# A change to a kernel

A Trainium2 kernel in Tile. Each change is traced through the code before it is run; then its result is given, and at the end why.

## The inputs

From the reference program:

~~~python
D_MODEL = 2048
BATCH = 1
SEQ = 512
DEPTH = 1
CHUNK = 64
N_PREV = 8
N_BAND = N_PREV + 1
MEM_LEN = 256
HEAD_DIM = 128
W_A = 512
CONV_WIDTH = 3
H_B = 8
W_B = H_B * HEAD_DIM
H_M = 4
W_M = H_M * HEAD_DIM
N_BRANCH = 3
MAX_REL = 256
EPS = 1e-6
SPLIT_SIZES = (W_A, W_A, W_A, W_A,
               W_B, W_B, W_B, W_B,
               W_M, W_M,
               D_MODEL, D_MODEL, D_MODEL)
N_IN = sum(SPLIT_SIZES)
kernel_name = "hybrid_gated_conv_chunkattn_memory"
_drawn_inputs = setup_inputs
def setup_inputs(seed: int = 0) -> dict:
    key = jax.random.key(seed)
    ks = jax.random.split(key, 20)
    f32 = jnp.float32
    nrm = lambda k, shape, scale: jax.random.normal(k, shape, f32) * scale
    return {
        "x": nrm(ks[0], (BATCH, SEQ, D_MODEL), 1.0),
        "mem": nrm(ks[1], (BATCH, MEM_LEN, D_MODEL), 1.0),
        "norm_g": 1.0 + nrm(ks[2], (DEPTH, D_MODEL), 0.02),
        "w_in": nrm(ks[3], (DEPTH, D_MODEL, N_IN), D_MODEL ** -0.5),
        "b_gate": nrm(ks[4], (DEPTH, N_BRANCH, D_MODEL), 0.02),
        "conv_w": nrm(ks[5], (DEPTH, CONV_WIDTH, W_A), CONV_WIDTH ** -0.5),
        "q_norm_g": 1.0 + nrm(ks[6], (DEPTH, HEAD_DIM), 0.02),
        "k_norm_g": 1.0 + nrm(ks[7], (DEPTH, HEAD_DIM), 0.02),
        "rel_table": nrm(ks[8], (DEPTH, 2 * MAX_REL + 1, H_B), 0.5),
        "mem_norm_g": 1.0 + nrm(ks[9], (DEPTH, D_MODEL), 0.02),
        "w_mem_kv": nrm(ks[10], (DEPTH, D_MODEL, 2 * W_M), D_MODEL ** -0.5),
        "mq_norm_g": 1.0 + nrm(ks[11], (DEPTH, HEAD_DIM), 0.02),
        "mk_norm_g": 1.0 + nrm(ks[12], (DEPTH, HEAD_DIM), 0.02),
        "w_branch_a": nrm(ks[13], (DEPTH, W_A, D_MODEL), W_A ** -0.5),
        "w_branch_b": nrm(ks[14], (DEPTH, W_B, D_MODEL), W_B ** -0.5),
        "w_branch_m": nrm(ks[15], (DEPTH, W_M, D_MODEL), W_M ** -0.5),
        "w_out": nrm(ks[16], (DEPTH, D_MODEL, D_MODEL), (2.0 * DEPTH * D_MODEL) ** -0.5),
    }
def setup_inputs(seed=0):
    import zlib
    import numpy as np
    out = dict(_drawn_inputs(seed))
    spreads = {}
    factors = {'norm_g': 5.846,
     'b_gate': 8.0,
     'q_norm_g': 64.0,
     'k_norm_g': 64.0,
     'rel_table': 35.968,
     'mem_norm_g': 64.0,
     'mq_norm_g': 64.0,
     'mk_norm_g': 64.0}
    for name, (base, spread) in spreads.items():
        noise = np.random.default_rng([zlib.crc32(name.encode()), seed]).standard_normal(out[name].shape)
        drawn = base * np.exp(spread * noise) if base else spread * noise
        out[name] = __import__('jax').numpy.asarray(drawn.astype(out[name].dtype))
    for name, factor in factors.items():
        out[name] = (out[name] * factor).astype(out[name].dtype)
    return out
~~~

## The kernel

This version passes the check below. Parts that the changes do not touch are left out, as marked.

~~~python
import heapq
from contextlib import ExitStack
import numpy as np
import concourse.bass as bass
import concourse.tile as tile
from concourse import mybir
from concourse.masks import make_identity
from concourse._compat import with_exitstack
F32 = mybir.dt.float32
F32R = mybir.dt.float32r
AF = mybir.ActivationFunctionType
ALU = mybir.AluOpType
AX = mybir.AxisListType
PSUM = bass.MemoryType.PSUM
P = 128
D = 2048
S = 512
MEM = 256
NK = D // P
NT = S // P
NMT = MEM // P
DH = 128
HB = 8
HM = 4
KB = 2
EPS = 1e-6
NEG = -1.0e30
ZLEN = 639
A_B, A_C, A_X, A_Z = 0, 512, 1024, 1536
C_Q, C_K, C_V, C_BZ = 2048, 3072, 4096, 5120
C_MQ, C_MZ = 6144, 6656
G_A, G_B, G_M = 7168, 9216, 11264
class Engine:
    def __init__(self, tc, engine):
        self.tc, self.engine, self.last = tc, engine, None
    def __getattr__(self, op):
        def call(*args, **kwargs):
            ins = getattr(self.engine, op)(*args, **kwargs)
            if self.last is not None:
                dep = mybir.DependencyInfo(mybir.DependencyClass.NoSync, mybir.DependencyReason.DATA)
                self.tc.add_manual_dep(ins.ins, self.last, dep, reason="in order")
            self.last = ins.ins.name
            return ins
        return call
class Step:
    def __init__(self, mm, split=None):
        self.mm, self.split = mm, split
        self.loads, self.adds, self.post = [], [], []
@with_exitstack
def trunk_layer(ctx: ExitStack, tc, x, mem, gx, gm, w_in, w_kv, bg, cw, hg, relz, w_a, w_b, w_m, w_o, out):
    nc = tc.nc
    PE, ACT, DVE = Engine(tc, nc.tensor), Engine(tc, nc.scalar), Engine(tc, nc.vector)
# ... lines 53 to 62 stand in the diff
    ident = cst.tile([P, P], F32, name="ident")
    make_identity(nc, ident)
    mhalf = cst.tile([P, 8], F32, name="mhalf")
    DVE.memset(mhalf, -0.5)
    gm_sb = cst.tile([P, NK], F32, name="gm_sb")
    gx_sb = cst.tile([P, NK], F32, name="gx_sb")
# ... lines 69 to 80 stand in the diff
        return psp.tile(list(shape), F32, tag="ps", name=name)
    steps, later, todo, at = [], [], [], {}
    clock, seq, budget = [0], [0], [0.0]
    LOAD, SPLIT, TASK = 6, 2, 1.35
    def after(n, fn):
        seq[0] += 1
        heapq.heappush(later, (clock[0] + n, seq[0], fn))
    def at_step(i, fn):
        at.setdefault(i, []).append(fn)
    def task(cost, fn):
        todo.append((cost, fn))
    def run_steps():
        for i in range(-LOAD, len(steps)):
            clock[0] = i
            if i + LOAD < len(steps):
                for fn in steps[i + LOAD].loads:
                    fn()
# ... lines 98 to 123 left out
    def rstd_of(ss, n, scale, name, r=None):
# ... lines 125 to 142 left out
        DVE.tensor_reduce(ss, ss4, axis=AX.X, op=ALU.add)
        return rstd_of(ss, 1, 1.0 / D, name, r)
    def split(hi, lo, f):
        ACT.copy(hi, f)
        DVE.tensor_tensor(lo, f, hi.bitcast(F32), op=ALU.subtract)
# ... lines 148 to 152 left out
    def load(src, name):
        raw = raw_tile(f"raw_{name}")
        SP.dma_start(raw, src.rearrange("(k p) n -> p k n", p=P))
        return raw
    def products(banks, w, acts, first, last, cont=False):
        whi, wlo = w
        for kk in range(KB):
            for t, ps in enumerate(banks):
                hi, lo = acts(kk, t)
                for i, (l, r) in enumerate(((hi, whi), (hi, wlo), (lo, whi))):
                    PE.matmul(ps, l, r[:, kk, :], start=first and kk == 0 and i == 0,
                              stop=last and kk == KB - 1 and i == 2, skip_group_check=cont)
    def slab(name, src, nk, act, nt, done):
        state = {}
        n = nk // KB
        for c in range(n):
            def do_load(c=c):
                state["raw", c] = load(src[c * KB * P:(c + 1) * KB * P, :], f"{name}_{c}")
            def do_split(c=c):
                state["w", c] = split_w(state["raw", c], f"{name}_{c}")
            def mm(c=c):
                if c == 0:
                    state["ps"] = [bank(f"ps_{name}_{t}") for t in range(nt)]
                products(state["ps"], state["w", c], lambda kk, t: act(c * KB + kk, t), c == 0, c == n - 1)
            st = Step(mm, do_split)
            st.loads.append(do_load)
            if c == n - 1:
                st.post.append(lambda: [done(t, state["ps"][t]) for t in range(nt)])
# ... lines 181 to 187 stand in the diff
        def loader(b, kh, nh, c):
# ... lines 189 to 200 stand in the diff
            if p == "P1":
                if bias is None:
                    cs["a"] = cs["b"] = new("pa")
                    for t in range(2):
                        ACT.copy(cs["a"][t], b[t])
                else:
                    cs["a"], cs["b"] = new("pa"), new("pb")
                    for t in range(2):
                        DVE.tensor_tensor(cs["a"][t], b[t], bias_of(0), op=ALU.add)
                        DVE.tensor_tensor(cs["b"][t], b[t], bias_of(1), op=ALU.add)
            if p == "P5":
                cs["f"] = new("pf")
                for t in range(2):
                    DVE.tensor_tensor(cs["f"][t], b[t], cs["b"][t], op=ALU.add)
            if p == "P6":
                cs["e"] = new("pe") if bias is None else cs["b"]
                for t in range(2):
# ... lines 218 to 222 left out
            if p == "P7":
                for t in range(2):
                    DVE.tensor_tensor(cs["f"][t], b[t], cs["f"][t], op=ALU.add)
                done(1, 2, cs["f"])
            if p == "P2":
                cs["g"] = new("pg")
                for t in range(2):
                    DVE.tensor_tensor(cs["g"][t], b[t], cs["a"][t], op=ALU.add)
                done(0, 0, cs["g"])
            if p == "P4":
                for t in range(2):
                    DVE.tensor_tensor(cs["a"][t], b[t], cs["a"][t], op=ALU.add)
                done(0, 2, cs["a"])
        for p in ORDER:
            for c in range(n):
                def do_split(p=p, c=c):
                    st8["w", p, c] = split_w(raw[source[p], c], f"{name}_{p}_{c}")
                def mm(p=p, c=c):
                    k = key[p]
# ... lines 242 to 248 stand in the diff
                    products(ps[k], st8["w", p, c], acts, opens and c == 0, c == n - 1, not opens)
                st = Step(mm, do_split)
                if c == n - 1:
                    st.post.append(lambda p=p: evac(p))
                steps.append(st)
        for c in range(n):
            steps[s0 + c].loads.append(loader("11", 0, 0, c))
# ... lines 256 to 275 stand in the diff
            piece(mraw[t], mem, t, j)
    first_loads(0)
    def mem_piece(t, k4):
        if not mT:
            for i in range(2):
                mT.append(slot(4 + i, f"mT{i}", (P, 8, MEM)))
        pt = bank(f"pt_mem{t}_{k4}", (P, 4, P))
        for j in range(4):
            PE.transpose(pt[:, j, :], mraw[t][:, k4, j * P:(j + 1) * P], ident)
        j = (k4 % 2) * 4
        DVE.tensor_tensor(mT[k4 // 2][:, j:j + 4, t * P:(t + 1) * P], pt,
                          gm_sb[:, 4 * k4:4 * k4 + 4].unsqueeze(2).broadcast_to([P, 4, P]), op=ALU.mult)
    def mem_rstd(t):
        row_rstd(squares(mraw[t], f"mem{t}"), f"mem{t}", rm[t])
    def heads_out(name, cells, t0, gcol, dst):
        st = {}
        n = len(cells)
        def sq(i, h2):
            if "ss" not in st:
                st["ss"] = sml.tile([P, 8], F32, tag="ss8", name=f"ss_{name}{t0}")
            for h in (2 * h2, 2 * h2 + 1):
                ACT.activation(junk[:, :DH], cells[i][:, h * DH:(h + 1) * DH], AF.Square,
                               accum_out=st["ss"][:, 4 * i + h:4 * i + h + 1])
        def rstd():
            st["r"] = rstd_of(st["ss"][:, :4 * n], 4 * n, 1.0 / DH, f"{name}{t0}")
        def scale(i):
            for h in range(4):
                hs = cells[i][:, h * DH:(h + 1) * DH]
                ACT.mul(hs, hs, st["r"][:, 4 * i + h:4 * i + h + 1])
        def turn(i):
            pt = bank(f"pq_{name}{t0 + i}", (P, 4, P))
            for h in range(4):
                PE.transpose(pt[:, h, :], cells[i][:, h * DH:(h + 1) * DH], ident)
            qt = cell(f"qt_{name}{t0 + i}", (P, 4, P))
            ACT.mul(qt, pt, gcol)
            after(2, lambda: SP.dma_start(dst(t0 + i), qt))
        for i in range(n):
            task(0.9, lambda i=i: sq(i, 0))
            task(0.9, lambda i=i: sq(i, 1))
        task(2.7, rstd)
        for i in range(n):
            task(1.1, lambda i=i: scale(i))
# ... lines 318 to 324 stand in the diff
        for c in range(NK // KB):
            for half in range(2):
                def do_load(c=c, half=half):
                    st["raw", c, half] = load(w_kv[c * KB * P:(c + 1) * KB * P, half * S:(half + 1) * S], f"kv{half}_{c}")
                def mm(c=c, half=half):
                    if c == 0:
                        st["ps"][half] = [bank(f"ps_kv{half}_{t}") for t in range(NMT)]
                    for k in range(c * KB, (c + 1) * KB):
                        for t, ps in enumerate(st["ps"][half]):
                            PE.matmul(ps, mT[k // 8][:, k % 8, t * P:(t + 1) * P], st["raw", c, half][:, k % KB, :],
                                      start=k == 0, stop=k == NK - 1)
                s = Step(mm)
                s.loads.append(do_load)
                if c == NK // KB - 1:
                    def post(half=half):
                        cells = []
                        for t in range(NMT):
                            kv = cell(f"kv{half}_{t}")
# ... lines 343 to 349 stand in the diff
                steps.append(s)
    kv_steps()
    for j in range(1, 4):
        steps[j - 1].loads.append(lambda j=j: first_loads(j))
    steps[2].loads.append(lambda: [SP.dma_start(d, s) for d, s in ((gx_sb, gx), (hg_sb, hg), (cw_sb, cw))])
    for i in range(16):
        steps[3 + i // 2].loads.append(lambda i=i: piece(xraw[i // 4], x, i // 4, i % 4))
    for k4 in range(4):
        at_step((-3, 0, 3, 5)[k4], lambda k4=k4: [mem_piece(t, k4) for t in range(NMT)])
    for t in range(NMT):
        at_step(9 + t, lambda t=t: mem_rstd(t))
    at_step(5, lambda: DVE.tensor_scalar_mul(qg, hg_sb, float(DH) ** -0.5))
    class Blocks:
        def __init__(self, pre, slots, place):
            self.pre, self.slots, self.place, self.at, self.part = pre, slots, place, {}, {}
# ... lines 365 to 371 stand in the diff
                self.part[key] = slot(self.place[key], name, (P, 8, MEM))
            return self.part[key][:, 4 * i:4 * i + 4, :]
        def split(self, b, i, key):
            if b not in self.at:
                self.at[b] = [slot(n, f"{self.pre}{b}_{w}", (P, 8, MEM), F32R)
                              for n, w in zip(self.slots[b], ("hi", "lo"))]
            rows = slice(4 * i, 4 * i + 4)
            split(self.at[b][0][:, rows, :], self.at[b][1][:, rows, :], self.f(key, i))
        def combine(self, d, a, b, op, i):
            DVE.tensor_tensor(self.f(d, i), self.f(a, i), self.f(b, i), op=op)
        def do(self, what, i):
            if what == "s1":
                self.combine("S12", (0, 1), (1, 1), ALU.add, i)
            elif what == "s2":
                self.combine("S12", "S12", (0, 0), ALU.subtract, i)
            elif what == "s4":
                self.combine("S4", (1, 0), "S12", ALU.subtract, i)
            elif what == "s3":
                self.combine((0, 1), (0, 0), (0, 1), ALU.subtract, i)
            else:
                key = {"A11": (0, 0), "S1": "S12", "S2": "S12", "S4": "S4", "S3": (0, 1), "A12": (1, 0), "A22": (1, 1)}
# ... lines 393 to 399 stand in the diff
            if j % 2:
                ACT.mul(xraw[t][:, j, :], xraw[t][:, j, :], r)
            else:
                DVE.tensor_scalar_mul(xraw[t][:, j, :], xraw[t][:, j, :], r)
    def x_turn(t, k4):
        pt = bank(f"pt_x{t}_{k4}", (P, 4, P))
        for j in range(4):
            PE.transpose(pt[:, j, :], xraw[t][:, k4, j * P:(j + 1) * P], ident)
        DVE.tensor_tensor(H.f((k4 // 2, t // 2), k4 % 2)[:, :, (t % 2) * P:(t % 2 + 1) * P], pt,
                          gx_sb[:, 4 * k4:4 * k4 + 4].unsqueeze(2).broadcast_to([P, 4, P]), op=ALU.mult)
    for t in range(NT):
        b = 2 + 2 * t
        at_step(b, lambda t=t: x_norm(t))
        at_step(b + 1, lambda t=t: [x_turn(t, 0), x_turn(t, 1)])
        at_step(b + 2, lambda t=t: [x_turn(t, 2), x_turn(t, 3)])
    for i in range(2):
        for n, what in ((6 + i, "A11"), (8 + i, "A12"), (11, "s1"), (12, "s3"), (13, "S3"), (14, "S1"), (15, "s2"),
                        (16, "s4"), (17 + i, "S4"), (19 + i, "S2"), (22 + i, "A22")):
            at_step(n, lambda i=i, what=what: H.do(what, i))
    def w_pair(src, c0, c1=None):
        cols = (c0, c0 + S if c1 is None else c1)
        def w(kh, nh, c):
# ... lines 422 to 461 stand in the diff
        pt = bank(f"pt_{name}", (P, 4, P))
        for j in range(4):
            PE.transpose(pt[:, j, :], c[:, j * P:(j + 1) * P], ident)
        put(pt)
    def conv():
        for j in range(4):
            u = uT[j // 2][:, j % 2, :]
            y = cell(f"cv{j}")
            ACT.mul(y, u, cw_sb[:, 2, j:j + 1])
            DVE.scalar_tensor_tensor(y[:, 1:], u[:, :S - 1], cw_sb[:, 1, j:j + 1], y[:, 1:], ALU.mult, ALU.add)
            DVE.scalar_tensor_tensor(y[:, 2:], u[:, :S - 2], cw_sb[:, 0, j:j + 1], y[:, 2:], ALU.mult, ALU.add)
# ... lines 473 to 479 stand in the diff
        turned(c, f"u{t}", put)
        if t == NT - 1:
            task(1.5, conv)
    def cx_done(half, t0, cells):
        for i, c in enumerate(cells):
            t = t0 + i
            if half:
                kept["x", t] = c
            else:
                def go(t=t, c=c):
                    DVE.tensor_mul(c, c, kept["x", t])
                    task(0.8, lambda: u_turn(t, c))
                task(0.1, go)
    def w_turn(t, c):
        def put(pt):
            wt = cell(f"wt{t}", (P, 4, P))
            ACT.copy(wt, pt)
            after(2, lambda: SP.dma_start(wt_d[:, :, t * P:(t + 1) * P], wt))
        turned(c, f"w{t}", put)
    def bz_conv_done(half, t0, cells):
        for i, c in enumerate(cells):
            t = t0 + i
            if half:
                kept["z", t] = c
                task(0.7, lambda c=c: silu(c, "az"))
            else:
                def go(t=t, c=c):
                    DVE.tensor_mul(c, c, kept["z", t])
                    task(0.8, lambda: w_turn(t, c))
                task(0.1, go)
    pair("cx", H.left, w_pair(w_in, A_C, A_X), cx_done)
# ... lines 511 to 648 stand in the diff
            ts = slice(t * P, (t + 1) * P)
# ... lines 650 to 656 stand in the diff
        g = {}
        s0 = len(steps)
        def get_g():
# ... lines 660 to 665 stand in the diff
                    mg[n] = slot(M_SLOT[n], f"mg{n}")
                DVE.tensor_tensor(mg[n][:, t, :], ps, g[t], op=ALU.mult)
                return
            DVE.tensor_tensor(g[t], ps, g[t], op=ALU.mult)
            DVE.tensor_tensor(mg[n][:, t, :], mg[n][:, t, :], g[t], op=ALU.add)
# ... lines 671 to 679 stand in the diff
            PE.transpose(pt[:, j, :], mg[n][:, t, j * P:(j + 1) * P], ident)
        ACT.copy(M.f((n // 2, t // 2), n % 2)[:, :, (t % 2) * P:(t % 2 + 1) * P], pt)
    n_c = len(steps)
    for n in range(4):
        branch("a", n, w_a, 4, ("ya",), True, None)
# ... lines 685 to 691 stand in the diff
        at_step(n_o + n, lambda what=what, i=i: M.do(what, i))
    def out_pair(i):
        xs = {}
        def done(half, t0, cells):
            ns = slice((2 * i + half) * S, (2 * i + half + 1) * S)
            for k, c in enumerate(cells):
                ts = slice((t0 + k) * P, (t0 + k + 1) * P)
                xr = xs.pop((half, t0 + k))
                DVE.tensor_tensor(c, c, xr, op=ALU.add)
                SP.dma_start(out[ts, ns], c)
        def get_x(half, t0):
            ns = slice((2 * i + half) * S, (2 * i + half + 1) * S)
            for t in (t0, t0 + 1):
# ... lines 705 to 711 stand in the diff
        out_pair(i)
    run_steps()
def kernel(x, mem, norm_g, w_in, b_gate, conv_w, q_norm_g, k_norm_g, rel_table,
           mem_norm_g, w_mem_kv, mq_norm_g, mk_norm_g, w_branch_a, w_branch_b, w_branch_m, w_out):
    import concourse.bacc as bacc
    from concourse.bass_utils import run_bass_kernel_spmd as run
    def cols(v, n):
        return np.ascontiguousarray(np.asarray(v).reshape(n, P).T)
    rev = np.asarray(rel_table)[0, ::-1, :].T
    relz = np.concatenate([np.repeat(rev[:, :1], 255, axis=1), rev[:, :384]], axis=1)
    ins = {
        "x": np.asarray(x)[0],
        "mem": np.asarray(mem)[0],
        "gx": cols(norm_g, NK),
        "gm": cols(mem_norm_g, NK),
        "w_in": np.asarray(w_in)[0],
        "w_kv": np.asarray(w_mem_kv)[0],
# ... lines 729 to 738 left out
    arrays, args = {}, []
    for name, a in ins.items():
        a = np.ascontiguousarray(a)
        arrays[f"in_{name}"] = a
        args.append(nc.dram_tensor(f"in_{name}", a.shape, mybir.dt.from_np(a.dtype), kind="ExternalInput").ap())
    args.append(nc.dram_tensor("out_y", (S, D), F32, kind="ExternalOutput").ap())
# ... lines 745 to 748 left out
~~~

## The check

Each version is built for the chip and then run in the instruction-level simulator with its race detector on. The run must end, and the outputs must be finite and agree with the reference within bounds. A version can fail by a data race, a semaphore race, a deadlock, NaN or inf, wrong values, a read of memory that it has not written, or a refusal by the build. The simulator fills memory that was never written with NaN and refuses most reads of bytes that still belong to an earlier tile. Tile gives a tile its slot at its first write; tiles of one tag take their slots in the order in which the code first writes them, while other ready work may be reordered; a deadlock over slots is found when the kernel is built. The race detector takes semaphore waits and drains, with what follows from them, as order. Queue order serves between TensorE's matmuls and transposes, except in the row-tile case below; on another engine it does not order a compute instruction's write after an earlier compute instruction's read, whatever the distance. It also counts as data races, when nothing orders them, two engines on one PSUM bank and 32-partition quadrant, reads included; two matmuls from different row tiles of one tiling mode into one bank and quadrant; and two Pool instructions in which different Q7 cores both read or both write the same 16 partitions, the cores being counted from each operand's start partition. A wait on an engine's compute instruction covers its earlier compute instructions. Most reads of SBUF or PSUM bytes last written under another tensor's name are refused, padding included.

## Change 1, to the kernel above

~~~diff
--- before.py
+++ after.py
@@ -53,10 +53,10 @@
     POOL, SP = Engine(tc, nc.gpsimd), Engine(tc, nc.sync)
     cst = ctx.enter_context(tc.tile_pool(name="cst", bufs=1))
     big = ctx.enter_context(tc.tile_pool(name="big", bufs=1))
-    ring = ctx.enter_context(tc.tile_pool(name="ring", bufs=12))
+    ring = ctx.enter_context(tc.tile_pool(name="ring", bufs=10))
     wst = ctx.enter_context(tc.tile_pool(name="wst", bufs=3))
-    cel = ctx.enter_context(tc.tile_pool(name="cel", bufs=12))
-    two = ctx.enter_context(tc.tile_pool(name="two", bufs=2))
+    cel = ctx.enter_context(tc.tile_pool(name="cel", bufs=10))
+    hds = ctx.enter_context(tc.tile_pool(name="hds", bufs=1))
     sml = ctx.enter_context(tc.tile_pool(name="sml", bufs=3))
     psp = ctx.enter_context(tc.tile_pool(name="psp", bufs=8, space=PSUM))
     dram = ctx.enter_context(tc.tile_pool(name="dram", bufs=1, space=bass.MemoryType.DRAM))
@@ -69,12 +69,14 @@
     cw_sb = cst.tile([P, 3, 4], F32, name="cw_sb")
     hg_sb = cst.tile([P, 4], F32, name="hg_sb")
     qg = cst.tile([P, 4], F32, name="qg")
-    junk = cst.tile([P, S], F32, name="junk")
+    junk = cst.tile([P, S], mybir.dt.bfloat16, name="junk")
     rm = [cst.tile([P, 1], F32, name=f"rm{t}") for t in range(NMT)]
     def slot(i, name, shape=(P, 4, S), dtype=F32):
         return big.tile(list(shape), dtype, tag=f"s{i}", name=name)
     def cell(name, shape=(P, S)):
         return cel.tile(list(shape), F32, tag="c", name=name)
+    def wide(name, shape=(P, 2, S)):
+        return hds.tile(list(shape), F32, tag="pp", name=name, bufs=2)
     def raw_tile(name, shape=(P, KB, S)):
         return ring.tile(list(shape), F32, tag="raw", name=name)
     def bank(name, shape=(P, S)):
@@ -181,7 +183,7 @@
             steps.append(st)
     ORDER = ("P1", "P5", "P6", "P3", "P7", "P2", "P4")
     LEFT = {"P1": "A11", "P5": "S1", "P6": "S2", "P3": "S4", "P7": "S3", "P2": "A12", "P4": "A22"}
-    def pair(name, left, w, done, bias=None):
+    def pair(name, left, w, done, bias=None, pool=()):
         n = NK // 2 // KB
         s0 = len(steps)
         raw, ps, cs, st8 = {}, {}, {}, {}
@@ -189,12 +191,13 @@
             def fn():
                 raw[b, c] = load(w(kh, nh, c), f"{name}_{b}{c}")
             return fn
-        def sub(dst, a, b, c):
-            return lambda: DVE.tensor_tensor(raw[dst, c], raw[a, c], raw[b, c], op=ALU.subtract)
+        def sub(what, dst, a, b, c):
+            eng = POOL if what in pool else DVE
+            return lambda: eng.tensor_tensor(raw[dst, c], raw[a, c], raw[b, c], op=ALU.subtract)
         source = {"P1": "11", "P5": "11", "P6": "11", "P3": "22", "P7": "12", "P2": "21", "P4": "21"}
         key = {"P1": "X", "P5": "Z", "P6": "Y", "P3": "Z", "P7": "Y", "P2": "V", "P4": "Y"}
         def bias_of(i):
-            return st8["bias"][:, i, :]
+            return st8["bias"][i]
         def evac(p):
             b = ps[key[p]]
             new = lambda what: [cell(f"{what}_{name}{t}") for t in range(2)]
@@ -242,7 +245,7 @@
                     if k not in ps:
                         ps[k] = [bank(f"ps{k}_{name}_{t}") for t in range(2)]
                     hi, lo = left(LEFT[p])
-                    opens = p in ("P1", "P5", "P6", "P2")
+                    opens = p in ("P1", "P5", "P2", "P6")
                     def acts(kk, t):
                         kt, ts = c * KB + kk, slice(t * P, (t + 1) * P)
                         return hi[:, kt, ts], lo[:, kt, ts]
@@ -256,20 +259,20 @@
             steps[s0 + 1 + c].loads.append(loader("12", 0, 1, c))
             steps[s0 + 7 + c].loads.append(loader("22", 1, 1, c))
             steps[s0 + 19 + c].loads.append(loader("21", 1, 0, c))
-            steps[s0 + c].adds.append(sub("11", "12", "11", c))
-            steps[s0 + 5 + c].adds.append(sub("11", "22", "11", c))
-            steps[s0 + (10, 12, 14, 16)[c]].adds.append(sub("12", "22", "12", c))
-            steps[s0 + (20, 21, 22, 24)[c]].adds.append(sub("21", "21", "11", c))
+            steps[s0 + c].adds.append(sub("T1", "11", "12", "11", c))
+            steps[s0 + 5 + c].adds.append(sub("T2", "11", "22", "11", c))
+            steps[s0 + (10, 12, 14, 16)[c] - (2 if "T3" in pool else 0)].adds.append(sub("T3", "12", "22", "12", c))
+            steps[s0 + (20, 21, 22, 24)[c] - (1 if "T4" in pool else 0)].adds.append(sub("T4", "21", "21", "11", c))
         if bias is not None:
             def load_bias():
                 st8["bias"] = bias()
-            steps[s0].loads.append(load_bias)
-    S_OF = {"A11": (0, 1), "A12": (10, 11), "S3": (2, 3), "S1": (6, 8), "S4": (7, 12), "S2": (4, 5), "A22": (9, 13)}
+            at_step(s0 - 2, load_bias)
+    S_OF = {"A11": (0, 1), "S1": (2, 3), "S2": (4, 5), "S4": (6, 7), "S3": (8, 9), "A12": (10, 11), "A22": (12, 13)}
     def piece(dst, src, t, j):
         SP.dma_start(dst[:, j, :], src[t * P:(t + 1) * P, j * S:(j + 1) * S])
     SP.dma_start(gm_sb, gm)
-    mraw = [slot(2 + t, f"mem{t}") for t in range(NMT)]
-    xraw = [slot((13, 9, 8, 6)[t], f"x{t}") for t in range(NT)]
+    mraw = [slot(8 + t, f"mem{t}") for t in range(NMT)]
+    xraw = [slot((13, 12, 3, 2)[t], f"x{t}") for t in range(NT)]
     mT = []
     def first_loads(j):
         for t in range(NMT):
@@ -318,7 +321,7 @@
         for i in range(n):
             task(1.0, lambda i=i: turn(i))
     mk_d = dram.tile([P, HM, MEM], F32, name="mk_d")
-    mv_d = dram.tile([P, NMT, S], F32, name="mv_d")
+    v_d = dram.tile([P, HB + HM, NT, DH], F32, name="v_d")
     mk_c = []
     def kv_steps():
         st = {"ps": {}}
@@ -343,7 +346,7 @@
                             ACT.mul(kv, st["ps"][half][t], rm[t])
                             cells.append(kv)
                             if half:
-                                after(2, lambda t=t, kv=kv: SP.dma_start(mv_d[:, t, :], kv))
+                                after(2, lambda t=t, kv=kv: SP.dma_start(v_d[:, HB:, t, :], kv.rearrange("p (h d) -> p h d", d=DH)))
                         if not half:
                             heads_out("mk", cells, 0, hg_sb[:, 3:4], lambda t: mk_d[:, :, t * P:(t + 1) * P])
                     s.post.append(post)
@@ -365,7 +368,7 @@
         def f(self, key, i):
             if key == (1, 1):
                 if key not in self.part:
-                    self.part[key] = [two.tile([P, 4, MEM], F32, tag="b", name=f"{self.pre}f_11{j}") for j in range(2)]
+                    self.part[key] = [wide(f"{self.pre}f_11{j}", (P, 4, MEM)) for j in range(2)]
                 return self.part[key][i]
             if key not in self.part:
                 name = self.pre + "f_" + "".join(map(str, key))
@@ -393,7 +396,7 @@
                 self.split(what, i, key[what])
         def left(self, b):
             return self.at[b]
-    H = Blocks("h", S_OF, {(0, 0): 12, (0, 1): 13, (1, 0): 7, "S12": 9, "S4": 13})
+    H = Blocks("h", S_OF, {(0, 0): 7, (0, 1): 13, (1, 0): 6, "S12": 12, "S4": 13})
     def x_norm(t):
         r = row_rstd(squares(xraw[t], f"x{t}"), f"x{t}")
         for j in range(4):
@@ -422,40 +425,42 @@
             r = (kh * NK // 2 + c * KB) * P
             return src[r:r + KB * P, cols[nh]:cols[nh] + S]
         return w
-    q_d = dram.tile([P, HB, S], F32, name="q_d")
-    k_d = dram.tile([P, HB, S], F32, name="k_d")
-    v_d = dram.tile([P, NT, 2 * S], F32, name="v_d")
-    z_d = dram.tile([P, NT, 2 * S], F32, name="z_d")
+    qk_d = dram.tile([P, HB, 2, S], F32, name="qk_d")
     mq_d = dram.tile([P, HM, S], F32, name="mq_d")
-    mz_d = dram.tile([P, NT, S], F32, name="mz_d")
+    z_d = dram.tile([P, HB + HM, NT, DH], F32, name="z_d")
+    yo_d = dram.tile([P, HB + HM, NT, DH], F32, name="yo_d")
     y_d = dram.tile([P, 4, S], F32, name="y_d")
     wt_d = dram.tile([P, 4, S], F32, name="wt_d")
     g_d = [dram.tile([P, NT, D], F32, name=f"g_d{b}") for b in "abm"]
     def spill(dst, cells, t0, n=2):
         for i, c in enumerate(cells):
-            after(n, lambda i=i, c=c: SP.dma_start(dst(t0 + i), c))
-    def qk_done(name, gcol, d):
+            after(n, lambda i=i, c=c: SP.dma_start(dst(t0 + i), by_head(c)))
+    def of_heads(d, h0, t):
+        return d[:, h0:h0 + 4, t, :]
+    def by_head(c):
+        return c.rearrange("p (h d) -> p h d", d=DH)
+    def qk_done(name, gcol, i):
         def done(half, t0, cells):
-            heads_out(f"{name}{half}", cells, t0, gcol, lambda t: d[:, 4 * half:4 * half + 4, t * P:(t + 1) * P])
+            heads_out(f"{name}{half}", cells, t0, gcol, lambda t: qk_d[:, 4 * half:4 * half + 4, i, t * P:(t + 1) * P])
         return done
     def silu(c, name):
         sg = cell(f"sg_{name}")
         ACT.activation(sg, c, AF.Sigmoid)
         DVE.tensor_mul(c, c, sg)
     def v_done(half, t0, cells):
-        spill(lambda t: v_d[:, t, half * S:(half + 1) * S], cells, t0)
+        spill(lambda t: of_heads(v_d, 4 * half, t), cells, t0)
     def silu_out(cells, t0, dst, name):
         for i, c in enumerate(cells):
-            task(0.7, lambda i=i, c=c: [silu(c, name), after(2, lambda: SP.dma_start(dst(t0 + i), c))])
+            task(0.7, lambda i=i, c=c: [silu(c, name), after(2, lambda: SP.dma_start(dst(t0 + i), by_head(c)))])
     def bz_done(half, t0, cells):
-        silu_out(cells, t0, lambda t: z_d[:, t, half * S:(half + 1) * S], "bz")
+        silu_out(cells, t0, lambda t: of_heads(z_d, 4 * half, t), "bz")
     def mqz_done(half, t0, cells):
         if half:
-            silu_out(cells, t0, lambda t: mz_d[:, t, :], "mz")
+            silu_out(cells, t0, lambda t: of_heads(z_d, HB, t), "mz")
         else:
             heads_out("mq", cells, t0, qg[:, 2:3], lambda t: mq_d[:, :, t * P:(t + 1) * P])
-    pair("q", H.left, w_pair(w_in, C_Q), qk_done("q", qg[:, 0:1], q_d))
-    pair("k", H.left, w_pair(w_in, C_K), qk_done("k", hg_sb[:, 1:2], k_d))
+    pair("q", H.left, w_pair(w_in, C_Q), qk_done("q", qg[:, 0:1], 0))
+    pair("k", H.left, w_pair(w_in, C_K), qk_done("k", hg_sb[:, 1:2], 1))
     pair("v", H.left, w_pair(w_in, C_V), v_done)
     kept, uT = {}, []
     def turned(c, name, put):
@@ -473,7 +478,7 @@
             after(3, lambda j=j, y=y: SP.dma_start(y_d[:, j, :], y))
     def u_turn(t, c):
         if not uT:
-            uT.extend(two.tile([P, 2, S], F32, tag="b", name=f"uT{i}") for i in range(2))
+            uT.extend(wide(f"uT{i}") for i in range(2))
         def put(pt):
             for i in range(2):
                 ACT.copy(uT[i][:, :, t * P:(t + 1) * P], pt[:, 2 * i:2 * i + 2, :])
@@ -511,138 +516,124 @@
     pair("bz", H.left, w_pair(w_in, C_BZ), bz_done)
     pair("mqz", H.left, w_pair(w_in, C_MQ), mqz_done)
     pair("az", H.left, w_pair(w_in, A_B, A_Z), bz_conv_done)
+    n_g = len(steps)
     def gate_pair(br, i, gc):
         bi = "abm".index(br)
         def bias():
-            b = two.tile([P, 2, S], F32, tag="b", name=f"bg_{br}{i}")
-            row = bg[bi:bi + 1, i * 2 * S:(i + 1) * 2 * S]
-            SP.dma_start(b, row.broadcast_to([P, 2 * S]).rearrange("p (a n) -> p a n", a=2))
+            b = [cell(f"bg_{br}{i}_{j}") for j in range(2)]
+            for j in range(2):
+                c0 = (2 * i + j) * S
+                SP.dma_start(b[j], bg[bi:bi + 1, c0:c0 + S].broadcast_to([P, S]))
             return b
         def done(half, t0, cells):
             for k, c in enumerate(cells):
-                task(0.7, lambda k=k, c=c: [
-                    ACT.activation(c, c, AF.Sigmoid),
-                    after(1, lambda: SP.dma_start(g_d[bi][:, t0 + k, (2 * i + half) * S:(2 * i + half + 1) * S], c))])
-        pair(f"g{br}{i}", H.left, w_pair(w_in, gc + 2 * S * i), done, bias)
+                after(1, lambda k=k, c=c: SP.dma_start(
+                    g_d[bi][:, t0 + k, (2 * i + half) * S:(2 * i + half + 1) * S], c))
+        pair(f"g{br}{i}", H.left, w_pair(w_in, gc + 2 * S * i), done, bias, ("T3", "T4"))
     for br, gc in (("a", G_A), ("b", G_B), ("m", G_M)):
         for i in range(2):
             gate_pair(br, i, gc)
     n_h = len(steps)
-    att = {}
-    LAG_T, LAG_V = 2, 4
-    def fetch(i, name, src, shape):
-        att[name] = slot(i, name, shape)
-        SP.dma_start(att[name], src)
-    def fetches():
-        for g in range(2):
-            s = 4 * g
-            hs, cs = slice(4 * g, 4 * g + 4), slice(g * S, (g + 1) * S)
-            yield (s, f"q{g}", q_d[:, hs, :], (P, 4, S))
-            yield (s + 1, f"k{g}", k_d[:, hs, :], (P, 4, S))
-            yield (s + 2, f"v{g}", v_d[:, :, cs], (P, NT, S))
-            yield (s + 3, f"z{g}", z_d[:, :, cs], (P, NT, S))
-        yield (8, "mq", mq_d[:, :, :], (P, 4, S))
-        yield (9, "mk", mk_d[:, :, :], (P, 4, MEM))
-        yield (10, "mv", mv_d[:, :, :], (P, NMT, S))
-        yield (11, "mz", mz_d[:, :, :], (P, NT, S))
-    for i, args in enumerate(fetches()):
-        at_step(n_h - 24 + (0, 0, 4, 4, 8, 8, 12, 12, 16, 16, 20, 20)[i], lambda args=args: fetch(*args))
-    def bias_of(h):
-        bias = cell(f"bias{h}")
-        skew = dram.tile([P, ZLEN], F32, tag="skew", name=f"skew{h}", bufs=2)
-        SP.dma_start(skew, relz[h:h + 1, :].broadcast_to([P, ZLEN]))
-        SP.dma_start(bias, bass.AP(tensor=skew.tensor, offset=skew.offset + 127, ap=[[ZLEN - 1, P], [1, S]]))
-        DVE.memset(bias[0:64, S - 64:], NEG)
-        return bias
-    units = [("b", h, t) for h in range(HB) for t in range(NT)] + [("m", h, t) for h in range(HM) for t in range(NT)]
+    units = [(h, t) for h in range(HB + HM) for t in range(NT)]
+    EVERY, LAG_T, LAG_V = 3, 2, 4
+    hd = {}
     live = {}
-    bias_h = {}
-    def operands(kind, h):
-        g, j = h // 4, h % 4
-        if kind == "b":
-            return att[f"q{g}"][:, j, :], att[f"k{g}"][:, j, :], att[f"v{g}"], att[f"z{g}"]
-        return att["mq"][:, j, :], att["mk"][:, j, :], att["mv"], att["mz"]
+    def take_qk(h):
+        qk = hds.tile([P, 2, S], F32, tag="qk", name=f"qk{h}")
+        if h < HB:
+            SP.dma_start(qk, qk_d[:, h, :, :])
+            bias = hds.tile([P, S], F32, tag="bias", name=f"bias{h}")
+            skew = dram.tile([P, ZLEN], F32, tag="skew", name=f"skew{h}", bufs=2)
+            SP.dma_start(skew, relz[h:h + 1, :].broadcast_to([P, ZLEN]))
+            SP.dma_start(bias, bass.AP(tensor=skew.tensor, offset=skew.offset + 127, ap=[[ZLEN - 1, P], [1, S]]))
+            DVE.memset(bias[0:64, S - 64:], NEG)
+            hd["bias", h] = bias
+        else:
+            SP.dma_start(qk[:, 0, :], mq_d[:, h - HB, :])
+            SP.dma_start(qk[:, 1, :MEM], mk_d[:, h - HB, :])
+        hd["qk", h] = qk
+    def take_v(h):
+        n = NT if h < HB else NMT
+        v = hds.tile([P, NT, DH], F32, tag="v", name=f"v{h}")
+        z = hds.tile([P, NT, DH], F32, tag="z", name=f"z{h}", bufs=2)
+        SP.dma_start(v[:, :n, :], v_d[:, h, :n, :])
+        SP.dma_start(z, z_d[:, h, :, :])
+        hd["v", h], hd["z", h] = v, z
     def scores(u):
-        kind, h, t = units[u]
-        n = (t + 1) * P if kind == "b" else MEM
-        qT, kT, _, _ = operands(kind, h)
-        ps = bank(f"psc_{kind}{u}")
-        PE.matmul(ps[:, :n], qT[:, t * P:(t + 1) * P], kT[:, :n], start=True, stop=True)
-        p = cell(f"p_{kind}{u}")
+        h, t = units[u]
+        n = (t + 1) * P if h < HB else MEM
+        qk = hd["qk", h]
+        ps = bank(f"psc{u}")
+        PE.matmul(ps[:, :n], qk[:, 0, t * P:(t + 1) * P], qk[:, 1, :n], start=True, stop=True)
+        pp = wide(f"p{u}")
+        p = pp[:, 0, :n]
         nm = sml.tile([P, 1], F32, tag="nm", name=f"nm{u}")
         rs = sml.tile([P, 1], F32, tag="rs", name=f"rs{u}")
-        if kind == "b":
-            DVE.tensor_tensor_reduce(p[:, :n], ps[:, :n], bias_h[h][:, S - n:], -1.0, 3.0e38, ALU.add, ALU.min, nm)
-            ACT.activation(p[:, :n], p[:, :n], AF.Exp, bias=nm, scale=-1.0, accum_out=rs)
+        if h < HB:
+            DVE.tensor_tensor_reduce(p, ps[:, :n], hd["bias", h][:, S - n:], -1.0, 3.0e38, ALU.add, ALU.min, nm)
+            ACT.activation(p, p, AF.Exp, bias=nm, scale=-1.0, accum_out=rs)
         else:
             DVE.tensor_reduce(nm, ps[:, :n], axis=AX.X, op=ALU.max, negate=True)
-            ACT.activation(p[:, :n], ps[:, :n], AF.Exp, bias=nm, accum_out=rs)
-        live[u] = {"p": p, "rs": rs, "n": n}
+            ACT.activation(p, ps[:, :n], AF.Exp, bias=nm, accum_out=rs)
+        live[u] = (pp, rs, n)
+        if t == NT - 1 and h + 1 < HB + HM:
+            take_qk(h + 1)
     def turn(u):
-        kind, h, t = units[u]
-        L = live[u]
-        ri = sml.tile([P, 1], F32, tag="ri", name=f"ri{u}", bufs=6)
-        DVE.reciprocal(ri, L["rs"])
-        pt = bank(f"ptp_{kind}{u}")
-        for kt in range(L["n"] // P):
-            PE.transpose(pt[:, kt * P:(kt + 1) * P], L["p"][:, kt * P:(kt + 1) * P], ident)
-        pT = cell(f"pT_{kind}{u}")
-        ACT.copy(pT[:, :L["n"]], pt[:, :L["n"]])
-        L.update(ri=ri, pT=pT)
+        pp, rs, n = live[u]
+        pt = bank(f"ptp{u}")
+        for kt in range(n // P):
+            PE.transpose(pt[:, kt * P:(kt + 1) * P], pp[:, 0, kt * P:(kt + 1) * P], ident)
+        DVE.reciprocal(rs, rs)
+        ACT.copy(pp[:, 1, :n], pt[:, :n])
     def values(u):
-        kind, h, t = units[u]
-        L, j = live.pop(u), h % 4
-        _, _, v, z = operands(kind, h)
-        js, nt = slice(j * DH, (j + 1) * DH), L["n"] // P
-        po = bank(f"po_{kind}{u}", (P, DH))
-        for kt in range(nt):
-            PE.matmul(po, L["pT"][:, kt * P:(kt + 1) * P], v[:, kt, js], start=(kt == 0), stop=(kt == nt - 1))
-        DVE.scalar_tensor_tensor(z[:, t, js], po, L["ri"], z[:, t, js], ALU.mult, ALU.mult)
-    ysp = {}
-    def y_turn(name, z, t, a, b):
+        h, t = units[u]
+        pp, rs, n = live.pop(u)
+        v, z = hd["v", h], hd["z", h]
+        po = bank(f"po{u}", (P, DH))
+        for kt in range(n // P):
+            PE.matmul(po, pp[:, 1, kt * P:(kt + 1) * P], v[:, kt, :], start=(kt == 0), stop=(kt == n // P - 1))
+        DVE.scalar_tensor_tensor(z[:, t, :], po, rs, z[:, t, :], ALU.mult, ALU.mult)
+        if t == NT - 1:
+            after(1, lambda: SP.dma_start(yo_d[:, h, :, :], z))
+            if h + 1 < HB + HM:
+                take_v(h + 1)
+    at_step(n_g - 3, lambda: [take_qk(0), take_v(0)])
+    for u in range(len(units)):
+        i = n_g + EVERY * u
+        at_step(i, lambda u=u: scores(u))
+        at_step(i + LAG_T, lambda u=u: turn(u))
+        at_step(i + LAG_V, lambda u=u: values(u))
+    ysp, yin = {}, {}
+    def y_in(name, h0, a):
+        yin[name] = slot(a, f"{name}_in", (P, 4, NT, DH))
+        SP.dma_start(yin[name], yo_d[:, h0:h0 + 4, :, :])
+    def y_turn(name, t, a, b):
         if name not in ysp:
             ysp[name] = (slot(a, f"{name}_hi", dtype=F32R), slot(b, f"{name}_lo", dtype=F32R))
         pt = bank(f"pt_{name}{t}", (P, 4, P))
         for j in range(4):
-            PE.transpose(pt[:, j, :], z[:, t, j * DH:(j + 1) * DH], ident)
+            PE.transpose(pt[:, j, :], yin[name][:, j, t, :], ident)
         ts = slice(t * P, (t + 1) * P)
         hi, lo = ysp[name][0][:, :, ts], ysp[name][1][:, :, ts]
         ACT.copy(hi, pt)
         DVE.tensor_tensor(lo, pt, hi.bitcast(F32), op=ALU.subtract)
-    def att_step(u):
-        def mm():
-            if u < len(units):
-                kind, h, t = units[u]
-                if kind == "b" and t == 0:
-                    for k in ((0, 1) if h == 0 else (h + 1,)):
-                        if k < HB:
-                            bias_h[k] = bias_of(k)
-                scores(u)
-            if 0 <= u - LAG_T < len(units):
-                turn(u - LAG_T)
-            if 0 <= u - LAG_V < len(units):
-                values(u - LAG_V)
-        return mm
-    ends = {16: ("yb0", "z0", 12, 13), 32: ("yb1", "z1", 0, 1), 48: ("ym", "mz", 2, 3)}
-    for u in range(len(units) + LAG_V):
-        st = Step(att_step(u))
-        e = u - LAG_V + 1
-        if e in ends:
-            name, z, a, b = ends[e]
-            st.post.append(lambda name=name, z=z, a=a, b=b: [
-                after(1 + t // 2, lambda t=t: y_turn(name, att[z], t, a, b)) for t in range(NT)])
-        steps.append(st)
-    def ya_of():
-        ysp["ya"] = (slot(4, "ya_hi", dtype=F32R), slot(5, "ya_lo", dtype=F32R))
-        for i in range(2):
-            a, b = raw_tile(f"yT{i}"), raw_tile(f"wT{i}")
-            SP.dma_start(a, y_d[:, 2 * i:2 * i + 2, :])
-            SP.dma_start(b, wt_d[:, 2 * i:2 * i + 2, :])
-            def go(i=i, a=a, b=b):
-                DVE.tensor_mul(a, a, b)
-                split(ysp["ya"][0][:, 2 * i:2 * i + 2, :], ysp["ya"][1][:, 2 * i:2 * i + 2, :], a)
-            after(6 + 2 * i, go)
-    at_step(n_h + 40, ya_of)
+    for name, h0, s_in, n, a, b in (("yb0", 0, 0, -20, 2, 3), ("yb1", 4, 1, -16, 4, 5), ("ym", HB, 0, -12, 6, 7)):
+        at_step(n_h + (n - 4 if name != "ym" else n - 1), lambda name=name, h0=h0, s_in=s_in: y_in(name, h0, s_in))
+        for t in range(NT):
+            at_step(n_h + n + t, lambda name=name, t=t, a=a, b=b: y_turn(name, t, a, b))
+    yc = {}
+    def ya_in():
+        yc["y"], yc["w"] = slot(1, "yT"), slot(0, "wT")
+        SP.dma_start(yc["y"], y_d[:, :, :])
+        SP.dma_start(yc["w"], wt_d[:, :, :])
+        ysp["ya"] = (slot(8, "ya_hi", dtype=F32R), slot(9, "ya_lo", dtype=F32R))
+    def ya_of(i):
+        a = yc["y"][:, 2 * i:2 * i + 2, :]
+        DVE.tensor_mul(a, a, yc["w"][:, 2 * i:2 * i + 2, :])
+        split(ysp["ya"][0][:, 2 * i:2 * i + 2, :], ysp["ya"][1][:, 2 * i:2 * i + 2, :], a)
+    at_step(n_h - 8, ya_in)
+    for i in range(2):
+        at_step(n_h - 4 + i, lambda i=i: ya_of(i))
     def act_y(names):
         def act(k, t):
             hi, lo = ysp[names[k // 4]]
@@ -650,7 +641,7 @@
             return hi[:, k % 4, ts], lo[:, k % 4, ts]
         return act
     mg = {}
-    M_SLOT = (6, 7, 8, 9)
+    M_SLOT = (10, 11, 12, 13)
     def branch(br, n, src, nk, names, first, end):
         bi = "abm".index(br)
         ns = slice(n * S, (n + 1) * S)
@@ -660,6 +651,9 @@
             for t in range(NT):
                 g[t] = cell(f"g_{br}{n}_{t}")
                 SP.dma_start(g[t], g_d[bi][:, t, ns])
+        def sigmoid():
+            for t in range(NT):
+                ACT.activation(g[t], g[t], AF.Sigmoid)
         def done(t, ps):
             if first:
                 if t == 0:
@@ -671,9 +665,10 @@
             if end is not None:
                 after(1, lambda: end(n, t))
         slab(f"w{br}{n}", src[:, ns], nk, act_y(names), NT, done)
-        steps[s0 + 1].loads.append(get_g)
-    M = Blocks("m", {"A11": (4, 5), "S1": (0, 1), "S2": (12, 13), "S4": (2, 3), "S3": (10, 7), "A12": (9, 8),
-                     "A22": (6, 11)}, {(0, 0): 10, (0, 1): 11, (1, 0): 6, "S12": 7, "S4": 8})
+        at_step(len(steps) - 4, get_g)
+        at_step(len(steps) - 2, sigmoid)
+    M = Blocks("m", {"A11": (8, 9), "S1": (2, 3), "S2": (4, 5), "S4": (6, 7), "S3": (0, 13), "A12": (11, 1),
+                     "A22": (10, 12)}, {(0, 0): 0, (0, 1): 1, (1, 0): 10, "S12": 11, "S4": 12})
     def m_turn(n, t):
         pt = bank(f"pt_m{n}_{t}", (P, 4, P))
         for j in range(4):
@@ -685,7 +680,7 @@
         branch("m", n, w_m, HM, ("ym",), False, None)
         branch("b", n, w_b, HB, ("yb0", "yb1"), False, m_turn)
     n_o = len(steps)
-    for n, what, i in ((-7, "A11", 0), (-6, "A11", 1), (-2, "s1", 0), (1, "S1", 0), (1, "s1", 1), (1, "S1", 1),
+    for n, what, i in ((-7, "A11", 0), (-6, "A11", 1), (-2, "s1", 0), (1, "s1", 1), (1, "S1", 0), (1, "S1", 1),
                        (3, "s2", 0), (3, "s2", 1), (4, "s4", 0), (4, "S2", 0), (5, "s4", 1), (5, "S2", 1),
                        (7, "S4", 0), (8, "S4", 1), (10, "s3", 0), (10, "s3", 1), (11, "S3", 0), (12, "S3", 1),
                        (14, "A12", 0), (15, "A12", 1), (18, "A22", 0), (19, "A22", 1)):
@@ -705,7 +700,7 @@
                 xs[half, t] = cell(f"xr{i}")
                 SP.dma_start(xs[half, t], x[t * P:(t + 1) * P, ns])
         s0 = len(steps)
-        pair(f"o{i}", M.left, w_pair(w_o, 2 * S * i), done)
+        pair(f"o{i}", M.left, w_pair(w_o, 2 * S * i), done, pool=("T3", "T4"))
         for n, args in ((15, (1, 0)), (19, (1, 2)), (23, (0, 0)), (27, (0, 2))):
             steps[s0 + n].loads.append(lambda args=args: get_x(*args))
     for i in range(2):
~~~

### Trace

1. Hunks in order.
   - Pools: `ring` 12 to 10, `cel` 12 to 10, `two` replaced by `hds`.
   - `junk` becomes bf16; `wide` is added (tag `pp`, 2 slots).
   - `pair` gets `pool`; `sub` may issue on POOL. The bias becomes two cells, loaded at `s0 - 2`. T3 and T4 may move 2 and 1 steps earlier.
   - `S_OF`, `mraw`, `xraw` and the `H` placements get new slot numbers.
   - `v_d`, `z_d`, `qk_d` and `yo_d` have new head-major layouts.
   - Attention moves inside the gate pairs, every 3 steps, with tags `qk`, `bias`, `v`, `z`, `pp`.
   - `y_in`, `y_turn`, `ya_in` and `ya_of` run before `n_h`. The sigmoid moves to the branches. `M_SLOT` and the `M` slots are renumbered.
   - The output pairs use POOL for T3 and T4.

2. Does the space still fit? The main changed pools, per partition:
   - Before: ring 12 x 4 KiB = 48, cel 12 x 2 = 24, two 2 x 4 = 8, junk 2, total 82 KiB.
   - After: ring 40, cel 20, pp 8, qk 4, bias 2, v 2, z 4, junk 1, total 81 KiB.
   
   The `big` tags remain s0 to s13. The total of these falls by 1024 bytes, so space is no new obstacle.

3. Is the bf16 `junk` a bad operand? The printed use is `ACT.activation(junk[:, :DH], ..., accum_out=st["ss"]...)`. The output is in SBUF and the sum is fp32. The body of `squares` is left out, so nothing is claimed for it.

4. Do the POOL subtractions have legal operands? `raw` tiles are fp32 in SBUF on 128 partitions, with no PSUM. The Trainium skill's GPSIMD page says a Pool instruction can read stale bytes when another core wrote them. Here every operand starts at partition 0, so each core meets only its own 16 partitions. T4 for c=0..3 moves to s0+19, 20, 21, 23. The P2 splits of "21" come at s0+18..21 (`SPLIT` = 2), so each comes before the overwrite. The P4 splits at s0+22..25 come after it.

5. How many `raw` slots does one pair hold? `n = NK // 2 // KB` = 16 // 2 // 2 = 4. Loads run `LOAD` = 6 steps ahead:
   - "11", c=0..3: issued at s0-6..s0-3.
   - "12": issued at s0-5..s0-2.
   - "22": `steps[s0 + 7 + c].loads`, issued at s0+1..s0+4.
   - "21": issued at s0+13..s0+16.

   Last reads:
   - "11" is changed in place by T1 and T2, split for P6, and last read by T4 at s0+20, 21, 22, 24 (q pair, empty `pool`).
   - "12" is read by T1 and T3 and last split for P7 at s0+14..17.
   - "22" is read by T2 at s0+5..8, split for P3 at s0+10..13, and read by T3 at s0+10, 12, 14, 16.

   T1, T2 and T3 write existing tiles, since `raw[dst, c]` has dst "11" or "12". They take no slot and free none.

6. Can "22" be placed in 10 slots? In the first pair, q, kv has 8 x 2 = 16 steps, so s0 = 16. Even with every kv raw tile released, "11" takes 4 slots and "12" takes 4. 22_0 (step 17) and 22_1 (step 18) fill 9 and 10. 22_2, at step 19, is the eleventh tile and 22_3 the twelfth. With 12 slots they fitted exactly.

7. Which release could give 22_2 a slot? The candidates:
   - 11_c: T4, from step 36.
   - 12_c: the P7 split, from step 30.
   - 22_0: its P3 split and T3, step 26.
   - 22_1: its P3 split at 27 and T3 at 28.
   
   The earliest is 22_0. `split` ends with `DVE.tensor_tensor(lo, f, hi.bitcast(F32), ...)`. The body of `split_w` is left out, but T3 for c=0 is printed and is itself a DVE read of 22_0.

8. Does anything before that need 22_2? `steps[s0 + 5 + c].adds.append(sub("T2", "11", "22", "11", c))` with c=2 is a DVE instruction at step 23 that reads `raw["22", 2]`. T3 for c=0 belongs to step 26. `Engine` adds a dependency from each instruction to the previous one on its engine ("in order"), so the scheduler cannot hoist T3_0 above T2_2.

9. Closing the loop: the DMA of 22_2 waits for the slot of 22_0. That slot waits for T3_0 on DVE. T3_0 stands behind T2_2 on DVE, and T2_2 waits for the DMA of 22_2. Could the omitted handling of `adds` shift this? A uniform shift keeps T2_2 (s0+7) before T3_0 (s0+10). In gate pairs T3_0 is at s0+8, on POOL. It frees 22_0 only together with the P3 split, still after T2_2, so the same shortage would recur there.

10. Do the renumbered slots of `H` hold? Slot 13 passes from x0 (last turned at step 4) to (0,1) at 7, then to S4's f at 16 after the S3 split at 13. Slots 4 and 5 pass from mT (last matmul at step 15) to S2 at 19. Slots 6 and 7 are read last at 16 and 15, and S4 splits at 17. These close.

11. Do attention and its outputs keep order? `pp` for u lives from i to i+4. u+2 begins at i+6, so two slots suffice. The last values come at n_g+145 and the `yo_d` store at n_g+146. `y_in("ym")` is at n_h-13 = n_g+155, after every writer. For memory heads only `:MEM` of k and `:2` of v are written, and only those are read.

12. Do 10 cells suffice in the later parts? In a gate pair, P1 holds bias 2, a 2 and b 2, making 6, and P5 adds f 2 only after the bias is last read, making 6 again. The branches hold two sets of 4 `g` cells. At n_h two last gate cells may be added, making 10, which fits.

13. Does `M` fit? S3 takes slot 0 at n_o+11, after s3 at +10 last read (0,0). A12 takes slot 1 at +14, after the S3 split at +12. A22 takes slot 10 at +18, after the A12 split at +15. No overlap appears.

14. Weighing: the layouts, slot maps and attention close as traced. The `ring` reduction does not. One pair needs twelve raw tiles alive together, and the in-order DVE chain makes the wait circular on every schedule from the q pair on. The forecast is a slot deadlock, found when the kernel is built and ahead of any value check.

Verdict before the run: it deadlocks (chance of passing: 4 in 100).

### Result

The version deadlocked.

~~~text
DeadlockException: Deadlock detected!
Tile raw_q_222_656 (needed by I-657, InstDMACopy from kernel.py::38) is waiting for a slot of tag 'raw' of pool 'ring' (bufs=10); all of that tag's slots are held by raw_q_110_464, raw_q_111_499, raw_q_112_510, raw_q_113_520, raw_q_120_497, raw_q_121_508, raw_q_122_518, raw_q_123_532, raw_q_220_606, raw_q_221_631.
If the tiles on a line above must be live at the same time, raise bufs= for their tag or give some of them another tag.
  line 740, in kernel: with tile.TileContext(nc) as tc:
~~~

## Trying a fix

Steps 5 to 9 found it: the 10 holders are four "11", four "12", `raw_q_220_606` and `raw_q_221_631`; `raw_q_222_656` is the eleventh. Raising `ring` costs 8 KiB, so "12" is released after T1 and reloaded for T3, which then overwrites "22".

~~~diff
--- before.py
+++ after.py
@@ -195,5 +195,5 @@
             eng = POOL if what in pool else DVE
             return lambda: eng.tensor_tensor(raw[dst, c], raw[a, c], raw[b, c], op=ALU.subtract)
-        source = {"P1": "11", "P5": "11", "P6": "11", "P3": "22", "P7": "12", "P2": "21", "P4": "21"}
+        source = {"P1": "11", "P5": "11", "P6": "11", "P3": "22", "P7": "22", "P2": "21", "P4": "21"}
         key = {"P1": "X", "P5": "Z", "P6": "Y", "P3": "Z", "P7": "Y", "P2": "V", "P4": "Y"}
         def bias_of(i):
@@ -259,8 +259,9 @@
             steps[s0 + 1 + c].loads.append(loader("12", 0, 1, c))
             steps[s0 + 7 + c].loads.append(loader("22", 1, 1, c))
-            steps[s0 + 19 + c].loads.append(loader("21", 1, 0, c))
+            steps[s0 + (12, 13, 19, 20)[c]].loads.append(loader("12r", 0, 1, c))
+            steps[s0 + 21 + c].loads.append(loader("21", 1, 0, c))
             steps[s0 + c].adds.append(sub("T1", "11", "12", "11", c))
             steps[s0 + 5 + c].adds.append(sub("T2", "11", "22", "11", c))
-            steps[s0 + (10, 12, 14, 16)[c] - (2 if "T3" in pool else 0)].adds.append(sub("T3", "12", "22", "12", c))
+            steps[s0 + (12, 13, 15, 16)[c] - (1 if "T3" in pool else 0)].adds.append(sub("T3", "22", "22", "12r", c))
             steps[s0 + (20, 21, 22, 24)[c] - (1 if "T4" in pool else 0)].adds.append(sub("T4", "21", "21", "11", c))
         if bias is not None:
~~~

T1 frees each "12" by s0+3, so "11" and "22" hold eight slots and two serve the reload. T3 falls after the P3 split of its chunk and before the P7 split; "21" loads two steps later, at s0+15 to s0+18, before its splits. Space stays at 81 KiB. The order of `adds` and splits rests on left-out lines, and ten `cel` slots may hide a second deadlock. Chance of passing: 66 in 100.

The patched version passed the check.

The run confirms that ten `raw` slots serve when "12" is loaded twice, and no `cel` deadlock appeared; no chip ran it. The patch removes the circular wait while `ring` stays at 10. It costs four more loads per pair and a later "21". In the pairs that use POOL, T3 now stands at s0+11, 12, 14 and 15, against s0+8, 10, 12 and 14 in change 1. The left-out order of `adds` and splits was assumed. Output pairs share the repaired `pair`.

## Why change 1 failed

The message gives the ten holders and the code gives the order: the build deadlocks when every release that could give a tile its slot waits for an instruction that reads that tile. Here the wait comes from the order that `Engine` keeps on DVE. Before the change the `loader` lines were the same, and the `sub` calls had the same operands and, for the q pair, the same steps. There `bufs=12` held all twelve tiles.

On a chip. The build stops while the instructions are being ordered, so no program exists and nothing reaches a chip.

The trace in hindsight. Steps 6 to 9 decided it. Recounted: s0 = 16, 22_2 issued at step 19, T2_2 at 23, T3_0 at 26, and the pools of step 2 at 82 and 81 KiB. Step 9's "uniform shift" of `adds`, and the split times of steps 4, 5 and 7, rest on the left-out part of `run_steps`; step 9's sentence on the gate pairs also leans on the omitted `split_w`. The result settles step 6's doubt about kv tiles: none holds a slot. Step 5's "free none" is false for T3: with the P3 split, its read ends the use of "22" and so frees that slot, as steps 7 to 9 count it. The lines that steps 10 to 13 argue about stand unedited in the patched version, whose pass agrees with their conclusions without testing each alone. No second fault showed, and step 9's gate-pair shortage is removed by the same repair.

To carry over. When a pool's `bufs` is cut, count the tiles alive at each new first write. Then check that at least one release can come without the waiting tile. A release cannot if it waits for a reader of that tile, whether by an engine's order, by data or through another slot.
